# A change to a kernel

A Trainium2 kernel in raw Bass. Each change is traced through the code before it is run; then its result is given, and at the end why.

## The inputs

From the reference program:

~~~python
D_MODEL = 1024
BATCH = 1
SEQ = 512
DEPTH = 1
GRID_W = 64
CTX_LEN = 256
N_HEADS = 8
N_KV_HEADS = 2
HEAD_DIM = 64
GQA_GROUP = N_HEADS // N_KV_HEADS
ATT_WIDTH = N_HEADS * HEAD_DIM
KV_WIDTH = N_KV_HEADS * HEAD_DIM
CONV_WIDTH = D_MODEL - ATT_WIDTH
CONV_GROUPS = 8
CONV_K = 3
WINDOW = 128
BLOCK = 128
ROPE_THETA = 10000.0
N_EXPERTS = 16
EC_CAPACITY_FACTOR = 2
D_EXPERT = 1024
EPS = 1e-6
IN_WIDTH = ATT_WIDTH + 2 * KV_WIDTH + 3 * CONV_WIDTH
SPLIT_POINTS = [ATT_WIDTH, ATT_WIDTH + KV_WIDTH, ATT_WIDTH + 2 * KV_WIDTH,
                ATT_WIDTH + 2 * KV_WIDTH + CONV_WIDTH, ATT_WIDTH + 2 * KV_WIDTH + 2 * CONV_WIDTH]
DEPTH_2 = 2
N_MIXERS = 2
N_POOL_LAYERS = (DEPTH_2 + 1) // 2
N_MLA_LAYERS = DEPTH_2 // 2
POOL_WINDOWS = (2, 4, 8, 16)
N_POOL_GROUPS = len(POOL_WINDOWS)
POOL_GROUP = D_MODEL // N_POOL_GROUPS
N_HEADS_2 = D_MODEL // 128
QK_NOPE = 128
QK_ROPE = 64
QK_HEAD = QK_NOPE + QK_ROPE
V_HEAD = 128
Q_LORA = 3 * D_MODEL // 4
Q_BLOCK = 128
def setup_inputs(seed=0):
    out = dict(first_inputs(seed))
    for name, value in second_inputs(seed + 1).items():
        if name != "x":
            out[name + "_2"] = value
    return out
def setup_inputs(seed=0):
    import zlib
    import numpy as np
    out = dict(_drawn_inputs(seed))
    spreads = {}
    factors = {'ctx': 3.254,
     'b_ada': 4.1,
     'sink': 8.0,
     'g_ffn': 2.806,
     'mla_q_norm_2': 8.0,
     'mla_kv_norm_2': 7.184,
     'mla_q_head_norm_2': 8.0,
     'mla_k_head_norm_2': 8.0}
    for name, (base, spread) in spreads.items():
        noise = np.random.default_rng([zlib.crc32(name.encode()), seed]).standard_normal(out[name].shape)
        drawn = base * np.exp(spread * noise) if base else spread * noise
        out[name] = __import__('jax').numpy.asarray(drawn.astype(out[name].dtype))
    for name, factor in factors.items():
        out[name] = (out[name] * factor).astype(out[name].dtype)
    return out
~~~

## The kernel

This version passes the check below. Parts that the changes do not touch are left out, as marked.

~~~python
from contextlib import ExitStack
import numpy as np
import concourse.bass as bass
from concourse import mybir
F32 = mybir.dt.float32
F32R = mybir.dt.float32r
I32 = mybir.dt.int32
ALU = mybir.AluOpType
ACT = mybir.ActivationFunctionType
AX_X = mybir.AxisListType.X
P = 128
T = 512
C = 256
D = 1024
KD = D // P
H, HD = 8, 64
NB = T // P
E, SLOTS = 16, 64
PAIRS = E // 2
F2 = 2816
KF = F2 // P
HALF_KF = KF // 2
MH, NOPE, ROPE = 8, 128, 64
KQ, KKV = 6, 2
EPS = 1e-6
# ... lines 26 to 32 stand in the diff
          ("kh_nope", 1), ("kh_rope", 1), ("g_final", KD)]
COL, NCOLS = {}, 0
for _n, _k in _names:
    COL[_n] = (NCOLS, _k)
    NCOLS += _k
_tables = [("ident", P), ("turn", P), ("lower", H), ("one_row", 15), ("two_rows", 14), ("slot", SLOTS), ("inv_freq", 1), ("rcount", 15)]
# ... lines 39 to 46 left out
def window_means():
    i, j = np.arange(P)[:, None], np.arange(P)[None, :]
    first, rest, before, low = [], [], [], []
    for w in WINDOWS:
        inside = (i <= j) & (j < i + w)
        count = np.minimum(np.arange(P) + 1, w).astype(np.float32)
        whole = (inside / count - (i == j)).astype(np.float32)
# ... lines 54 to 59 left out
def shape_tables():
# ... lines 61 to 63 left out
    put("ident", np.eye(P))
# ... lines 65 to 76 left out
    put("slot", np.arange(1, SLOTS + 1))
# ... lines 78 to 96 left out
def build(nc, A, out):
    st = ExitStack()
    with st:
        def sem(name):
            return st.enter_context(nc.semaphore(name))
        base = 16512
        def place(name, shape, dt, at):
            return nc.alloc_sbuf_tensor_at(name, shape, dt, offset=base + at)
        def up(n):
            return (n + 31) // 32 * 32
        KB = 1024
        TILE = T * 4
        X0, HH, HL, G = 0, 16 * KB, 32 * KB, 48 * KB
        ST = G + KF * 2 * TILE
        WH = ST + STAGE * WIDE * 4
        WL = WH + 2 * WIDE * 4
        TM = WL + 2 * WIDE * 4
        CO = TM + 11 * TILE
        x = place("x", [P, KD, T], F32, X0)
        hH = place("hH", [P, KD, T], F32R, HH)
        hL = place("hL", [P, KD, T], F32R, HL)
# ... lines 118 to 120 left out
        std = place("std", [P, T], F32, TM)
        rstd = place("rstd", [P, T], F32, TM + TILE)
        ssq = place("ssq", [P, T], F32, TM + 2 * TILE)
        sq = place("sq", [P, 2, T], F32, TM + 3 * TILE)
        hraw = place("hraw", [P, 2, T], F32, TM + 5 * TILE)
        sg = place("sg", [P, 2, T], F32, TM + 7 * TILE)
        gf = place("gf", [P, 2, T], F32, TM + 9 * TILE)
# ... lines 128 to 134 left out
        stat = place("stat", [P, 64], F32, c2 + 544 + 256 + 96)
# ... lines 136 to 155 left out
        ring = place("ring", [P, 2 * RING, 1024], F32, G + 24 * KB)
        xt = place("xt", [P, NB, D], F32, G)
        pos = place("pos", [E, T], F32, HL)
        scan = place("scan", [E, T], F32, HL + 2 * KB)
        work = place("work", [E, 2, T], F32, HL + 4 * KB)
        xs = place("xs", [P, D], F32, G + 16 * KB)
# ... lines 162 to 170 stand in the diff
        pickg = place("pickg", [P, NB, P], F32, G + 22 * KB)
        pickgT = place("pickgT", [P, T], F32, TM + 9 * TILE)
        af = place("af", [P, NB, E], F32, TM + 4 * TILE)
        posT = place("posT", [P, NB, E], F32, TM + 4 * TILE + 256)
        top = place("top", [E, 8, 8], F32, TM + 4 * TILE + 512)
        wr = place("wr", [P, KD, E], F32, c2 + 1408)
# ... lines 177 to 181 left out
        gL = place("gL", [P, KF, T], F32R, G + KF * TILE)
        tokH = place("tokH", [P, NB, D], F32R, G)
        tokL = place("tokL", [P, NB, D], F32R, G + 16 * KB)
# ... lines 185 to 193 left out
        pT2 = [place("pT2a", [P, NB, T], F32, G + 74 * KB), place("pT2b", [P, NB, T], F32, TM)]
        select = place("select", [MH, MH + MH // 2, P], F32, TM + 7 * TILE)
        rstd_q = place("rstd_q", [P, T], F32, TM + 10 * TILE)
        head_std = place("head_std", [MH, T], F32, G + 74 * KB)
        head_rstd = place("head_rstd", [MH, T], F32, G + 76 * KB)
        qsum = [place("qsum_a", [4, T], F32, TM + TILE), place("qsum_b", [4, T], F32, TM + 2 * TILE)]
# ... lines 200 to 203 left out
        V2 = place("V2", [P, NB, D], F32, HL)
        prob2 = place("prob2", [P, 4, T], F32, TM + 7 * TILE)
        cmask = place("cmask", [P, T], F32, TM + 6 * TILE)
# ... lines 207 to 211 left out
        pb = [pair[i // 2][:, 512 * (i % 2):512 * (i % 2) + 512] for i in range(8)]
        def col(name, k=0):
            return cols[:, COL[name][0] + k:COL[name][0] + k + 1]
        def tab(name, n=None):
            a, k = TAB[name]
            return tabs[:, a:a + (n or k)]
# ... lines 218 to 225 left out
        strip_hi, strip_lo, strip_used = sem("strip_hi"), sem("strip_lo"), sem("strip_used")
# ... lines 227 to 238 left out
        p_turned, pt_act, pt_fifth, pv_done = sem("p_turned"), sem("pt_act"), sem("pt_fifth"), sem("pv_done")
        kz_cleared, kz_ready, window_loaded = sem("kz_cleared"), sem("kz_ready"), sem("window_loaded")
        att_hi, att_lo = sem("att_hi"), sem("att_lo")
        logits_summed, wr_scaled, shift_summed, shift_copied = sem("logits_summed"), sem("wr_scaled"), sem("shift_summed"), sem("shift_copied")
        wr_loaded, logits_done, lmax, aff_exp, aff_ready = sem("wr_loaded"), sem("logits_done"), sem("lmax"), sem("aff_exp"), sem("aff_ready")
        aff_turned, top_step, pos_turned, posT_ready = sem("aff_turned"), sem("top_step"), sem("pos_turned"), sem("posT_ready")
# ... lines 245 to 255 stand in the diff
        pos_loaded, mask_loaded, angle, sines = sem("pos_loaded"), sem("mask_loaded"), sem("angle"), sem("sines")
        hq_sq, hq_summed, hq_std, hq_rstd, hq_out = sem("hq_sq"), sem("hq_summed"), sem("hq_std"), sem("hq_rstd"), sem("hq_out")
        kr_cleared, gained, select_loaded, spread = sem("kr_cleared"), sem("gained"), sem("select_loaded"), sem("spread")
        k_made, keyed, v_made, valued = sem("k_made"), sem("keyed"), sem("v_made"), sem("valued")
        qsum_copied, qsum_turned, qstat_step, qstat_std, scale_ready = sem("qsum_copied"), sem("qsum_turned"), sem("qstat_step"), sem("qstat_std"), sem("scale_ready")
        out_stored = sem("out_stored")
# ... lines 262 to 294 left out
        RAW0 = [sum(k for r, k in enumerate(KT[:q]) if not FOLDED[r]) for q in range(12)]
        HI0 = [sum(k for r, k in enumerate(KT[:q]) if r not in (NH2, N1A)) for q in range(12)]
        LO0 = [sum(k for r, k in enumerate(KT[:q]) if IS_SPLIT[r]) for q in range(12)]
# ... lines 298 to 322 left out
        def count(it, before, per, n):
            return before * per + n if it is None else it * per + (before * per + n)
        def shifted(n, it, by=4):
# ... lines 326 to 338 left out
        LAST = (PAIRS - 1) * 24
# ... lines 340 to 343 left out
        def _(sp):
            sp.dma_start(cols[:, :], A["cols"]).then_inc(cols_loaded, 16)
            def ada(a):
                if 4 <= a < 20:
                    sp.wait_ge(ada_used, a - 3)
                elif a >= 20:
                    sp.wait_ge(ada_added, a - 19)
                k, b = (a // 2, a % 2) if a < 16 else (a % 8, a // 8)
                sp.dma_start(adaw[:, a % 4, :], A["w_ada"][k * P:k * P + P, b * 1024:b * 1024 + 1024])\
                  .then_inc(ada_landed[a % 4], 16)
            def strip(n, src, it=None):
                if n >= STAGE:
                    sp.wait_ge(strip_lo, shifted(n - STAGE + 1, it))
                sp.dma_start(stage[:, n % STAGE, 0:width[n]], src).then_inc(strip_landed[n % STAGE], 16)
            def ffn_tiles(n0, f, it):
                for j in range(2):
                    g = j if it is None else it * 2 + j
                    strip(n0 + 2 * j, A["gate"][f][g], it)
                    strip(n0 + 2 * j + 1, A["up"][f][g], it)
            def ffn(n0, f, start=0):
                down = A["down"][f]
                with sp.Fori(start, KF // 2) as i:
                    ffn_tiles(n0, f, i)
                d0 = n0 + 2 * KF
                with sp.Fori(0, KD // 2) as i:
                    for j in range(4):
                        strip(d0 + j, down[i * 4 + j], i)
            for a in range(16):
                ada(a)
                if a == 3:
                    sp.dma_start(x[:, :, :], A["x"].rearrange("p (k t) -> p k t", k=KD)).then_inc(x_loaded, 16)
                    sp.dma_start(tabs[:, :], A["tabs"][:, 0:NTAB]).then_inc(small_loaded, 16)
                if a == 7:
                    strip(W_IN, A["w_in"][0])
                    strip(W_IN + 1, A["w_in"][1])
                if a == 9:
                    sp.dma_start(ctx[:, :, :], A["ctx"].rearrange("p (k t) -> p k t", k=KD)).then_inc(ctx_loaded, 16)
            sp.dma_start(rope[:, :, :], A["rope"].rearrange("p (k t) -> p k t", k=2)).then_inc(small_loaded, 16)
            sp.dma_start(wr[:, :, :], A["w_router"].rearrange("p (k e) -> p k e", k=KD)).then_inc(wr_loaded, 16)
            for n in range(18):
                if n == 6:
                    sp.wait_ge(mod_summed, 2)
                    sp.dma_start(window[:, :], A["window"][:, 0:C + 3 * P]).then_inc(window_loaded, 16)
                    sp.dma_start(window_first[:, :], A["window"][:, C + 3 * P:2 * C + 5 * P]).then_inc(window_loaded, 16)
                if n >= 2:
                    strip(W_IN + n, A["w_in"][n])
                if n < 16:
                    ada(16 + 2 * n)
# ... lines 392 to 420 stand in the diff
                strip(POOL + n, A["pool_w"][POOL_STRIP[n]])
            sp.wait_ge(strip_used, POOL)
            sp.dma_start(band_raw[:, :], A["tabs"][:, NTAB:NTAB + NBAND]).then_inc(band_loaded, 16)
            ffn(FFN2A, 1)
            ffn(FFN1B, 2)
            for n in range(9):
                strip(M_IN + n, A["mla_in"][LAT_ORDER[n]])
                if n == 4:
                    sp.wait_ge(strip_used, M_IN)
                    sp.dma_start(posi[:, :], A["positions"]).then_inc(pos_loaded, 16)
                    sp.dma_start(select[:, :, :], A["select"].rearrange("h (k p) -> h k p", p=P)).then_inc(select_loaded, 16)
            for n in range(2):
                strip(M_K + n, A["kv_up"][n])
            for n in range(12):
                strip(M_Q + n, A["q_up"][Q_ORDER[n]])
            for n in range(2):
                strip(M_V + n, A["kv_up"][2 + n])
            sp.wait_ge(h_lo, LO0[N2B])
            sp.dma_start(cmask[:, :], A["causal"]).then_inc(mask_loaded, 16)
            for n in range(8):
                strip(M_OUT + n, A["mla_out"][n])
            ffn(FFN2B, 3)
            for m in range(KD):
                sp.wait_ge(out_taken, T_FFN2B + KF + m + 1)
                sp.dma_start(out[:, m * T:(m + 1) * T], x[:, m, :]).then_inc(out_stored, 16)
            sp.wait_ge(out_stored, 16 * KD)
# ... lines 447 to 459 left out
        def _(act):
            def hi(n, it=None):
# ... lines 462 to 465 left out
                if FFN1A <= n < FFN1A + 2:
                    act.wait_ge(exp_used, LAST + 18)
                elif FFN1A + 2 <= n < FFN1A + 4 and it is None:
# ... lines 469 to 471 left out
                act.activation(halves(n)[0], stage[:, n % STAGE, 0:width[n]], ACT.Copy).then_inc(strip_hi, 1)
# ... lines 473 to 476 left out
            def root(q, features, at=6):
# ... lines 478 to 492 left out
            def prepare(q, k, src, gain, it=None):
                g = k if it is None else it * 2 + k
                act.wait_ge(ssq_done, shifted(SS0[q] + k, it, 2) if k or it is not None else SS0[q])
                act.activation(sq[:, (SQ0[q] + k) % 2, :], src[:, g, :], ACT.Square).then_inc(sq_done, 1)
                a = COL[gain][0]
                scale = cols[:, a + k:a + k + 1] if it is None else cols[:, bass.ds(it * 2 + (a + k), 1)]
                dst = (nH if q == NQL else hH)[:, g, :]
                act.activation(dst, src[:, g, :], ACT.Copy, scale=scale).then_inc(h_hi, 1)
            def ffn(n0, t0, f, q):
                def inner(tile, it):
# ... lines 503 to 506 left out
                    act.activation(dst, gf[:, tile % 2, :], ACT.Copy).then_inc(g_hi, 1)
# ... lines 508 to 526 left out
                def added(m, it):
# ... lines 528 to 530 left out
                    else:
                        act.wait_ge(ssq_done, shifted(SS0[q1] + m, it, 2) if m or it is not None else SS0[q1])
# ... lines 533 to 558 left out
            for half in range(4):
                act.wait_ge(ada_used, 15 + half // 2)
                act.activation(mod_row[:, half * 512:(half + 1) * 512], pb[half][0:2, :], ACT.Copy).then_inc(mod_rowed, 1)
# ... lines 562 to 568 left out
            for k in range(4):
                act.wait_ge(out_taken, 9 + 3 * k)
                act.activation(catH[:, 4 + k, :], conv[:, k, :], ACT.Copy).then_inc(cat_hi, 1)
            def att_exp(u):
# ... lines 573 to 575 left out
                act.activation(p, p, ACT.Exp, bias=stat[:, 16 + u % 4:17 + u % 4], scale=SCALE1,
                               accum_out=stat[:, 20 + u % 4:21 + u % 4]).then_inc(exp_done, 1)
            def att_turned(u):
# ... lines 579 to 582 left out
                if len(kv_tiles[n]) == 5:
                    act.activation(PT[:, j, 4, a * P:(a + 1) * P], pb[5][:, 0:P], ACT.Copy).then_inc(pt_fifth, 1)
                act.activation(PT[:, j, 0:4, a * P:(a + 1) * P],
                               pb[4 + 2 * (u % 2)][:, :].rearrange("p (k q) -> p k q", k=4), ACT.Copy).then_inc(pt_act, 1)
            def att_out(n):
                act.wait_ge(pv_done, n + 1)
                act.activation(catH[:, 0:4, n * P:(n + 1) * P], pb[7][:, :].rearrange("p (k q) -> p k q", k=4), ACT.Copy)\
                   .then_inc(att_hi, 1)
            for u in range(len(UNITS) + LAG1 + 2):
# ... lines 592 to 595 left out
                if block_at(u - LAG1 - 2) is not None:
# ... lines 597 to 606 left out
            def token_out(k):
                act.wait_ge(x_turned, k + 1)
                act.activation(xt[:, :, k * P:(k + 1) * P], pb[4 + 2 * (k % 2)][:, :].rearrange("p (i f) -> p i f", i=NB), ACT.Copy)\
# ... lines 610 to 619 left out
            act.activation(stat[:, 16:20], pb[7][:, 0:NB], ACT.Sqrt, bias=eps[:, 0:1], scale=1.0 / D).then_inc(std_done, 1)
            act.activation(stat[:, 36:37], eps[:, 0:1], ACT.Exp)
            act.wait_ge(lmax, 2)
            for i in range(NB):
                act.activation(af[:, i, :], af[:, i, :], ACT.Exp, bias=stat[:, 4 + i:5 + i], scale=1.0,
                               accum_out=stat[:, 8 + i:9 + i]).then_inc(aff_exp, 1)
            token_out(KD - 1)
            def tokens_out(it, p):
                act.wait_ge(gathered, count(it, p, 2, 1))
                act.activation(xs[:, 0:512], pb[6][:, :], ACT.Copy).then_inc(xs_act, 1)
            def tokens_turned(it, p):
                act.wait_ge(xs_turned, count(it, p, 2, 1))
                for k in range(4):
                    ins = act.activation(xsT[:, k, :], pb[2][:, k * P:(k + 1) * P], ACT.Identity, bias=mod[:, 24 + k:25 + k],
                                         scale=gain1[:, 16 + k:17 + k])
                ins.then_inc(xsT_act, 1)
            def silu(it, p):
                act.wait_ge(exp_used, count(it, p, 24, 16))
                for half in range(2):
                    act.activation(sil[:, half * 512:(half + 1) * 512], pb[half][:, :], ACT.Silu).then_inc(sil_done, 1)
# ... lines 640 to 650 stand in the diff
                silu(i, 0)
# ... lines 652 to 660 stand in the diff
            act.wait_ge(gain_ready, 7)
            act.wait_ge(exp_used, LAST + 20)
            for k in range(KD):
                act.wait_ge(x_added, (PAIRS - 1) * KD + k + 1)
                act.activation(hH[:, k, :], x[:, k, :], ACT.Copy, scale=both_gains[:, k:k + 1]).then_inc(h_hi, 1)
                act.activation(squares[:, k, :], x[:, k, :], ACT.Square).then_inc(sq_done, 1)
# ... lines 667 to 673 left out
            act.activation(stat[:, 0:4], pb[7][:, 0:NB], ACT.Sqrt, bias=eps[:, 0:1], scale=1.0 / D).then_inc(std_done, 1)
            act.wait_ge(both_step, 2)
            act.activation(stat[:, 12:16], stat[:, 8:12], ACT.Sqrt, bias=eps[:, 0:1], scale=1.0 / D).then_inc(std_done, 1)
# ... lines 677 to 680 left out
            act.activation(stat[:, 0:NB], pb[7][:, 0:NB], ACT.Sqrt, bias=eps[:, 0:1], scale=1.0 / D).then_inc(std_done, 1)
            def token_hi(half):
                act.wait_ge(strip_used, POOL + 2 * half + 2)
                act.wait_ge(rstd_done, NMA + 1)
                for i in range(NB):
                    act.activation(tokH[:, i, 512 * half:512 * half + 512], pb[POOL_BANKS[half][i]][:, :], ACT.Copy,
                                   scale=stat[:, NB + i:NB + i + 1]).then_inc(tok_hi, 1)
# ... lines 688 to 696 left out
            for j in range(9):
                hi(M_IN + j + 2)
                if j == 0:
                    root(NMB, D)
# ... lines 701 to 720 left out
            def key_out(h):
# ... lines 722 to 727 left out
                act.activation(kn[:, h, :], pb[K_BANKS[g][m]][:, :], ACT.Copy).then_inc(keyed, 1)
            def value_out(r):
# ... lines 730 to 734 left out
                act.activation(V2[:, i, 512 * g:512 * g + 512], pb[V_BANKS[i]][:, :], ACT.Copy).then_inc(valued, 1)
            def qsum_out(group):
                act.wait_ge(hq_summed, (15, 21)[group])
                act.activation(qsum[group][:, :], pb[4 + group][0:4, :], ACT.Copy).then_inc(qsum_copied, 1)
# ... lines 739 to 772 left out
            def soft(u):
# ... lines 774 to 776 left out
                act.activation(p, p, ACT.Exp, bias=stat[:, 16 + u % 4:17 + u % 4], scale=q_scale(h, b),
                               accum_out=stat[:, 20 + u % 4:21 + u % 4]).then_inc(exp_done, 1)
            def turn_out(u):
# ... lines 780 to 783 left out
                act.activation(pT2[h % 2][:, 0:b + 1, b * P:(b + 1) * P],
                               pb[2 + u % 2][:, 0:(b + 1) * P].rearrange("p (k q) -> p k q", q=P), ACT.Copy).then_inc(pt_act, 1)
            def head_out(h):
                act.wait_ge(pv_done, NB + h + 1)
                act.activation(oH[:, h, :], pb[4 + h % 2][:, :], ACT.Copy).then_inc(att_hi, 1)
# ... lines 789 to 800 left out
        def _(pe):
# ... lines 802 to 809 left out
            def norm_sum(q, at=6):
# ... lines 811 to 815 left out
                pe.matmul(pb[at][:, 0:WID[q]], ones[:, :], ssq[:, 0:WID[q]], start=True, stop=True).then_inc(norm_summed, 1)
# ... lines 817 to 848 left out
            for s in range(18):
# ... lines 850 to 862 left out
                if s in ROT_AT:
# ... lines 864 to 868 left out
                    pe.matmul(pb[4 + r % 2][:, :], tab("turn"), src, start=True, stop=True).then_inc(turned, 1)
# ... lines 870 to 924 left out
            for u in range(len(UNITS) + LAG1 + 1):
# ... lines 926 to 931 left out
                if block_at(u - LAG1 - 1) is not None:
# ... lines 933 to 945 left out
            def turn_x(k):
                if k >= 2:
                    pe.wait_ge(xt_ready, k - 1)
                for i in range(NB):
                    mm = pe.transpose(pb[4 + 2 * (k % 2)][:, i * P:(i + 1) * P], x[:, k, i * P:(i + 1) * P], tab("ident"))
# ... lines 951 to 966 left out
            for i in range(NB):
                mm = pe.transpose(pb[5][0:E, i * P:(i + 1) * P], af[:, i, :], tab("ident"))
            mm.then_inc(aff_turned, 1)
            pe.wait_ge(top_step, 20)
            for i in range(NB):
                mm = pe.transpose(pb[5][:, i * E:(i + 1) * E], pos[:, i * P:(i + 1) * P], tab("ident", E)[0:E, :])
            mm.then_inc(pos_turned, 1)
            pe.wait_ge(xt_ready, 8)
            def gather(it, p):
                pe.wait_ge(pick_ready, count(it, p, 1, 1))
# ... lines 977 to 981 left out
            def turn_tokens(it, p):
                for half, copied in enumerate((xs_act, xs_dve)):
                    pe.wait_ge(copied, count(it, p, 1, 1))
                    for k in range(4):
                        c = (4 * half + k) * P
                        mm = pe.transpose(pb[2 + half][:, k * P:(k + 1) * P], xs[:, c:c + P], tab("ident"))
# ... lines 988 to 1000 stand in the diff
                        pe.wait_ge(xsT_act, count(it, p, 1, 1))
# ... lines 1002 to 1012 stand in the diff
                        scatter(it, p - 1, 2 * k - 4)
                        scatter(it, p - 1, 2 * k - 3)
            def turn_hidden(it, p):
                for half in range(2):
                    pe.wait_ge(hid_done, count(it, p, 2, half + 1))
                    for k in range(4):
                        c = (4 * half + k) * P
                        mm = pe.transpose(pb[half][:, k * P:(k + 1) * P], hid[:, c:c + P], tab("ident"))
                    mm.then_inc(hid_turned, 1)
            def down(it, p):
                for k in range(8):
                    if k == 0:
# ... lines 1025 to 1046 stand in the diff
            with pe.Fori(0, PAIRS - 1) as i:
                gather(i, 1)
                turn_hidden(i, 0)
                turn_tokens(i, 1)
                down(i, 0)
                gate_up(i, 1)
                pe.wait_ge(x_added, count(i, 0, KD, KD))
            turn_hidden(None, PAIRS - 1)
            down(None, PAIRS - 1)
            for k in range(3):
                scatter(None, PAIRS - 1, k)
            pe.wait_ge(strip_lo, FFN1A + 2)
            for k in range(KD):
# ... lines 1060 to 1064 left out
                if k + 3 < KD:
                    scatter(None, PAIRS - 1, k + 3)
# ... lines 1067 to 1177 left out
            def turn(r, src):
# ... lines 1179 to 1186 left out
                pe.matmul(pb[7 - r % 2][:, :], tab("turn"), src, start=True, stop=True).then_inc(turned, 1)
# ... lines 1188 to 1335 left out
        def _(dve):
            def lo(n, it=None):
# ... lines 1338 to 1342 left out
                dve.tensor_tensor(low, stage[:, n % STAGE, 0:w], high, ALU.subtract).then_inc(strip_lo, 1)
# ... lines 1344 to 1347 left out
            def add(q, k, it=None, src=None):
# ... lines 1349 to 1351 left out
                dve.tensor_tensor(ssq[:, 0:w], ssq[:, 0:w], sq[:, (SQ0[q] + k) % 2, 0:w] if src is None else src, ALU.add).then_inc(ssq_done, 1)
# ... lines 1353 to 1355 left out
            def norm_low(q, src, gain, high, low, shift=None):
                w = WID[q]
                dve.wait_ge(rstd_done, q + 1)
                for k in range(KT[q] + 1):
                    if k < KT[q]:
                        if q or k >= 2:
                            dve.wait_ge(h_hi, HI0[q] + max(k - 1, 0))
                            dve.wait_ge(h_lo, LO0[q] + (max(k - 1, 0) if low is not None else 0))
# ... lines 1364 to 1374 left out
            def lowered(q, k, src, gain, it=None):
                g = k if it is None else it * 2 + k
                a = COL[gain][0]
                scale = cols[:, a + k:a + k + 1] if it is None else cols[:, bass.ds(it * 2 + (a + k), 1)]
                high, low = (nH, nL) if q == NQL else (hH, hL)
                dve.wait_ge(h_hi, shifted(HI0[q] + k + 1, it, 2))
                dve.scalar_tensor_tensor(out=low[:, g, :], in0=src[:, g, :], scalar=scale, in1=high[:, g, :],
                                         op0=ALU.mult, op1=ALU.subtract).then_inc(h_lo, 1)
# ... lines 1383 to 1417 left out
            for j, at in ((0, 0), (1, 48)):
                dve.tensor_tensor(mod[:, at:at + 16], pb[7][:, j:32:2], bias, ALU.add).then_inc(mod_ready, 1)
# ... lines 1420 to 1487 left out
            for k in range(4):
                dve.wait_ge(cat_hi, k + 1)
                dve.tensor_tensor(catL[:, 4 + k, :], conv[:, k, :], catH[:, 4 + k, :], ALU.subtract).then_inc(cat_lo, 1)
# ... lines 1491 to 1523 left out
            def att_low(n):
                dve.wait_ge(att_hi, n + 1)
                dve.tensor_tensor(catL[:, 0:4, n * P:(n + 1) * P], pb[7][:, :].rearrange("p (k q) -> p k q", k=4),
                                  catH[:, 0:4, n * P:(n + 1) * P], ALU.subtract).then_inc(att_lo, 1)
# ... lines 1528 to 1594 left out
            dve.wait_ge(pos_turned, 1)
# ... lines 1596 to 1601 left out
            def picks(it, p, weighted):
                for k in range(NB):
                    for j in range(2):
                        e = slice(2 * p + j, 2 * p + j + 1) if it is None else bass.ds(it * 2 + (2 * p + j), 1)
                        o = (pickg if weighted else pick)[:, k, 64 * j:64 * j + 64]
                        if weighted:
                            ins = dve.tensor_scalar(o, tab("slot"), posT[:, k, e], af[:, k, e], ALU.is_equal, ALU.mult)
                        else:
                            ins = dve.tensor_scalar(o, tab("slot"), posT[:, k, e], stat[:, 20 + k:21 + k], ALU.is_equal, ALU.mult)
                ins.then_inc(pickg_ready if weighted else pick_ready, 1)
            def tokens_out(it, p):
                dve.wait_ge(gathered, count(it, p, 2, 2))
                dve.tensor_copy(xs[:, 512:1024], pb[7][:, :]).then_inc(xs_dve, 1)
            def tokens_turned(it, p):
                dve.wait_ge(xs_turned, count(it, p, 2, 2))
# ... lines 1617 to 1620 left out
            def hidden(it, p):
                for half in range(2):
                    dve.wait_ge(sil_done, count(it, p, 2, half + 1))
                    c = half * 512
                    dve.tensor_tensor(hid[:, c:c + 512], sil[:, c:c + 512], pb[2 + half][:, :], ALU.mult).then_inc(hid_done, 1)
            def hidden_turned(it, p):
# ... lines 1627 to 1634 stand in the diff
                                             op0=ALU.mult, op1=ALU.add).then_inc(x_added, 1)
                    if it is None:
                        if k:
# ... lines 1638 to 1643 stand in the diff
            with dve.Fori(0, PAIRS - 1) as i:
                dve.wait_ge(gathered, count(i, 0, 2, 2))
                picks(i, 1, False)
                hidden(i, 0)
                tokens_out(i, 1)
# ... lines 1649 to 1658 stand in the diff
                dve.scalar_tensor_tensor(out=hL[:, k, :], in0=x[:, k, :], scalar=both_gains[:, k:k + 1], in1=hH[:, k, :],
                                         op0=ALU.mult, op1=ALU.subtract).then_inc(h_lo, 1)
            lo(FFN1A)
            lo(FFN1A + 1)
            expert_out(None, PAIRS - 1)
            both(KD - 1)
            for k in (KD - 2, KD - 1):
                add(NFIN, k, src=squares[:, k, :])
            lo(FFN1A + 2)
            for k in range(KD):
                gain = final_squared[:, k:k + 1]
                if k == 0:
                    dve.tensor_scalar(ssq_final[:, :], squares[:, 0, :], gain, None, ALU.mult).then_inc(final_added, 1)
                else:
                    dve.wait_ge(final_added, k)
                    dve.scalar_tensor_tensor(out=ssq_final[:, :], in0=squares[:, k, :], scalar=gain, in1=ssq_final[:, :],
# ... lines 1675 to 1689 left out
            for r, column in enumerate((r12, r1)):
                for i in range(NB):
                    dve.tensor_scalar(sq[:, r, i * P:(i + 1) * P], tab("ident"), column[:, i:i + 1], None, ALU.mult).then_inc(both_step, 1)
# ... lines 1693 to 1700 left out
            def ffn(n0, t0, f, q):
                def inner(tile, it):
# ... lines 1703 to 1711 left out
                    g = tile if it is None else it * 2 + tile
                    dve.tensor_tensor(gL[:, g, :], gf[:, s, :], gH[:, g, :], ALU.subtract).then_inc(g_lo, 1)
# ... lines 1714 to 1767 left out
            def token_lo(half):
                dve.wait_ge(rstd_done, NMA + 1)
                for i in range(NB):
                    dve.wait_ge(tok_hi, NB * half + i + 1)
                    dve.scalar_tensor_tensor(out=tokL[:, i, 512 * half:512 * half + 512], in0=pb[POOL_BANKS[half][i]][:, :],
                                             scalar=stat[:, NB + i:NB + i + 1], in1=tokH[:, i, 512 * half:512 * half + 512],
                                             op0=ALU.mult, op1=ALU.subtract).then_inc(tok_lo, 1)
# ... lines 1775 to 1794 left out
            def angles_turns():
# ... lines 1796 to 1798 left out
                dve.tensor_scalar(ang[:, :], posf[:, :], tab("inv_freq"), None, ALU.mult).then_inc(angle, 1)
# ... lines 1800 to 1921 left out
            for u in range(MH * NB + LAG + 3):
# ... lines 1923 to 1929 left out
                if head_at(u - LAG - 3) is not None:
                    h = head_at(u - LAG - 3)
                    dve.wait_ge(att_hi, NB + h + 1)
                    dve.tensor_tensor(oL[:, h, :], pb[4 + h % 2][:, :], oH[:, h, :], ALU.subtract).then_inc(att_lo, 1)
            residual(M_OUT, T_MOUT, N2B, lambda m: ones[:, 0:1], "ffn2b")
            ffn(*ffns[3])
def kernel(**inputs):
# ... lines 1937 to 1946 left out
    def strips(w, per=1, halves=1):
# ... lines 1948 to 1968 left out
    experts = _np.concatenate([_np.stack(by_tile[:2], 2).reshape(PAIRS, 16, P, 2, 1024), by_tile[2]], 1)
# ... lines 1970 to 2018 left out
~~~

## The check

Each version is built for the chip and then run in the instruction-level simulator with its race detector on. The run must end, and the outputs must be finite and agree with the reference within bounds. A version can fail by a data race, a semaphore race, a deadlock, NaN or inf, wrong values, a read of memory that it has not written, or a refusal by the build. The simulator fills memory that was never written with NaN and refuses most reads of bytes that still belong to an earlier tile.

## Change 1, to the kernel above

~~~diff
--- before.py
+++ after.py
@@ -26,7 +26,7 @@
 MASKED = -1e30
 STAGE = 4
 WIDE = HALF_KF * P
-RING = 12
+RING, SPARE = 12, 4
 _names = [("c", KD), ("cctx", KD), ("b_ada", 48), ("g_mix", KD), ("g_ffn", KD), ("conv_w", 12), ("sink", H),
           ("ffn1a", KD), ("ffn2a", KD), ("ffn1b", KD), ("ffn2b", KD), ("mixa", KD), ("mixb", KD),
           ("pool_scale", KD), ("q_norm", KQ), ("kv_norm", KKV), ("qh_nope", 1), ("qh_rope", 1),
@@ -162,9 +162,14 @@
         xsT = place("xsT", [P, KD, P], F32, HH)
         sil = place("sil", [P, 1024], F32, HH + 4 * KB)
         hid = place("hid", [P, 1024], F32, HH + 8 * KB)
-        firstH = place("firstH", [P, 2, KD * P], F32R, G + 56 * KB)
-        firstL = place("firstL", [P, 2, KD * P], F32R, G + 64 * KB)
-        squares = place("squares", [P, KD, T], F32, G + 72 * KB)
+        firstH = place("firstH", [P, 2, KD * P], F32R, G + 24 * KB)
+        firstL = place("firstL", [P, 2, KD * P], F32R, G + 32 * KB)
+        squares = place("squares", [P, KD, T], F32, G + 40 * KB)
+        spare = [place(f"spare{i}", [P, 2, 1024], F32, at) for i, at in enumerate((G + 120 * KB, HL + 8 * KB, TM + 5 * TILE, HL))]
+        yH = place("yH", [P, D], F32R, G + 16 * KB)
+        yL = place("yL", [P, D], F32R, TM)
+        pickT = place("pickT", [P, T], F32R, TM + 10 * TILE)
+        slot_gate = stat[:, 28:29]
         ssq_final = place("ssq_final", [P, T], F32, G + 4 * KB)
         hidT = place("hidT", [P, 8, P], F32, HH + 12 * KB)
         pick = place("pick", [P, NB, P], F32, G + 20 * KB)
@@ -245,11 +250,13 @@
         x_turned, xt_ready = sem("x_turned"), sem("xt_ready")
         exp_landed = [sem(f"exp_landed{i}") for i in range(RING)]
         exp_used = sem("exp_used")
+        spare_landed = [sem(f"spare_landed{i}") for i in range(SPARE)]
         pick_ready, pickg_ready, pg_turned, pgT_ready = sem("pick_ready"), sem("pickg_ready"), sem("pg_turned"), sem("pgT_ready")
         gathered, xs_act, xs_dve, xs_turned = sem("gathered"), sem("xs_act"), sem("xs_dve"), sem("xs_turned")
         xsT_act, xsT_dve, sil_done, hid_done = sem("xsT_act"), sem("xsT_dve"), sem("sil_done"), sem("hid_done")
         hid_turned, hidT_act, hidT_dve = sem("hid_turned"), sem("hidT_act"), sem("hidT_dve")
-        y_act, y_dve, scattered, x_added = sem("y_act"), sem("y_dve"), sem("scattered"), sem("x_added")
+        y_high, y_low, scattered, x_added = sem("y_high"), sem("y_low"), sem("scattered"), sem("x_added")
+        one_hot = sem("one_hot")
         final_added, both_step, both_spread = sem("final_added"), sem("both_step"), sem("both_spread")
         band_loaded, band_ready = sem("band_loaded"), sem("band_ready")
         tok_hi, tok_lo, pooled = sem("tok_hi"), sem("tok_lo"), sem("pooled")
@@ -392,29 +399,39 @@
                     ada(17 + 2 * n)
             for n in range(8):
                 strip(W_OUT + n, A["w_out"][n])
-            def experts(d, it):
-                w = 2 * (d % RING)
-                sp.dma_start(ring[:, w:w + 2, :], A["experts"][it, d].rearrange("p (e f) -> p e f", e=2)).then_inc(exp_landed[d % RING], 16)
+            def experts(d, it, slot):
+                w = 2 * slot
+                sp.dma_start(ring[:, w:w + 2, :], A["experts"][it, d].rearrange("p (e f) -> p e f", e=2)).then_inc(exp_landed[slot], 16)
+            def spare_tile(i):
+                sp.dma_start(spare[i][:, :, :], A["experts"][0, RING + i].rearrange("p (e f) -> p e f", e=2)).then_inc(spare_landed[i], 16)
             sp.wait_ge(pv_done, NB)
             sp.wait_ge(pt_act, 32)
             sp.wait_ge(att_lo, NB)
             sp.wait_ge(cat_lo, 4)
             for d in range(8):
-                experts(d, 0)
+                experts(d, 0, d)
             sp.wait_ge(strip_lo, FFN1A)
             sp.wait_ge(strip_used, FFN1A)
             for d in range(8, RING):
-                experts(d, 0)
-            with sp.Fori(0, PAIRS - 1) as i:
-                for d in range(24):
-                    sp.wait_ge(exp_used, i * 24 + (d + 1))
-                    experts((d + RING) % 24, i + (d + RING) // 24)
-            for d in range(8):
-                sp.wait_ge(exp_used, LAST + d + 1)
-                experts(d + RING, PAIRS - 1)
-            for d in range(4):
-                sp.wait_ge(exp_used, LAST + RING + d + 1)
-                sp.dma_start(ring[:, 2 * d:2 * d + 2, :], A["experts"][PAIRS - 1, 20 + d].rearrange("p (e f) -> p e f", e=2)).then_inc(exp_landed[d], 16)
+                experts(d, 0, d)
+            spare_tile(0)
+            spare_tile(1)
+            spare_tile(2)
+            sp.wait_ge(pos_turned, 1)
+            spare_tile(3)
+            def slot_of(d):
+                return (d - SPARE) % RING
+            for t in range(RING):
+                d = t + RING + SPARE
+                sp.wait_ge(exp_used, t + 1)
+                experts(d % 24, d // 24, slot_of(d))
+            with sp.Fori(0, PAIRS - 2) as i:
+                for d in range(4, 28):
+                    sp.wait_ge(exp_used, i * 24 + (24 + d - RING + 1))
+                    experts(d % 24, i + (1 + d // 24), slot_of(d))
+            for d in range(4, 24):
+                sp.wait_ge(exp_used, LAST + d - RING + 1)
+                experts(d, PAIRS - 1, slot_of(d))
             ffn_tiles(FFN1A, 0, None)
             ffn(FFN1A, 0, start=1)
             for n in range(4):
@@ -640,11 +657,14 @@
             def hidden_turned(it, p):
                 act.wait_ge(hid_turned, count(it, p, 2, 1))
                 act.activation(hidT[:, 0:4, :], pb[0][:, :].rearrange("p (k s) -> p k s", k=4), ACT.Copy).then_inc(hidT_act, 1)
+            def slot_gates(it, p):
+                act.wait_ge(pg_turned, count(it, p, 1, 1))
+                act.activation(pickgT[:, :], pb[6][:, :], ACT.Copy, accum_out=slot_gate).then_inc(pgT_ready, 1)
             def expert_out(it, p):
                 act.wait_ge(exp_used, count(it, p, 24, 24))
-                act.activation(xs[:, 0:512], pb[4][:, :], ACT.Copy).then_inc(y_act, 1)
-                act.wait_ge(pg_turned, count(it, p, 1, 1))
-                act.activation(pickgT[:, :], pb[6][:, :], ACT.Copy).then_inc(pgT_ready, 1)
+                act.wait_ge(pgT_ready, count(it, p, 1, 1))
+                for half in range(2):
+                    act.activation(yH[:, half * 512:(half + 1) * 512], pb[4 + half][:, :], ACT.Copy, scale=slot_gate).then_inc(y_high, 1)
             tokens_out(None, 0)
             tokens_turned(None, 0)
             with act.Fori(0, PAIRS - 1) as i:
@@ -652,9 +672,11 @@
                 tokens_out(i, 1)
                 hidden_turned(i, 0)
                 tokens_turned(i, 1)
+                slot_gates(i, 0)
                 expert_out(i, 0)
             silu(None, PAIRS - 1)
             hidden_turned(None, PAIRS - 1)
+            slot_gates(None, PAIRS - 1)
             hi(FFN1A)
             hi(FFN1A + 1)
             expert_out(None, PAIRS - 1)
@@ -988,13 +1010,24 @@
                     mm.then_inc(xs_turned, 1)
             def scatter(it, p, k):
                 if k == 0:
-                    pe.wait_ge(pgT_ready, count(it, p, 1, 1))
-                    pe.wait_ge(y_act, count(it, p, 1, 1))
-                if k == 4:
-                    pe.wait_ge(y_dve, count(it, p, 1, 1))
+                    pe.wait_ge(one_hot, count(it, p, 1, 1))
+                if k % 4 == 0:
+                    pe.wait_ge(y_low, count(it, p, 2, 1 + k // 4))
                 if k >= 2:
                     pe.wait_ge(x_added, count(it, p, KD, k - 1))
-                pe.matmul(pb[7 - k % 2][:, :], xs[:, k * P:(k + 1) * P], pickgT[:, :], start=True, stop=True).then_inc(scattered, 1)
+                pe.matmul(pb[7 - k % 2][:, :], yH[:, k * P:(k + 1) * P], pickT[:, :], start=True, stop=False)
+                pe.matmul(pb[7 - k % 2][:, :], yL[:, k * P:(k + 1) * P], pickT[:, :], start=False, stop=True).then_inc(scattered, 1)
+            def weights_of(it, p, d):
+                if it is None and p == 0 and RING <= d < 16:
+                    pe.wait_ge(spare_landed[d - RING], 16)
+                    return spare[d - RING]
+                if it is None and p == 0 and d < RING:
+                    pe.wait_ge(exp_landed[d], 16)
+                    return ring[:, 2 * d:2 * d + 2, :]
+                slot = (d - SPARE) % RING
+                loads = (1 if d < 12 else 2) if slot < 8 else (0 if d < 4 else 1)
+                pe.wait_ge(exp_landed[slot], count(it, p, 32, 16 * loads))
+                return ring[:, 2 * slot:2 * slot + 2, :]
             def gate_up(it, p):
                 for k in range(KD):
                     if k == 0:
@@ -1002,11 +1035,11 @@
                         pe.wait_ge(xsT_dve, count(it, p, 1, 1))
                     for g in range(2):
                         d = 2 * k + g
-                        pe.wait_ge(exp_landed[d % RING], count(it, p, 16 * 24 // RING, 16 * (d // RING + 1)))
+                        w = weights_of(it, p, d)
                         for half in range(2):
                             for j in range(2):
                                 mm = pe.matmul(pb[2 * g + half][64 * j:64 * j + 64, :], xsT[:, k, 64 * j:64 * j + 64],
-                                               ring[:, 2 * (d % RING) + j, half * 512:(half + 1) * 512],
+                                               w[:, j, half * 512:(half + 1) * 512],
                                                start=(k == 0), stop=(k == KD - 1))
                         mm.then_inc(exp_used, 1)
                     if it is not None and 2 <= k < 6:
@@ -1025,22 +1058,18 @@
                         pe.wait_ge(hidT_act, count(it, p, 1, 1))
                     if k == 4:
                         pe.wait_ge(hidT_dve, count(it, p, 1, 1))
-                    d = 16 + k
-                    if it is None and k >= 4:
-                        d = k - 4
-                        pe.wait_ge(exp_landed[d], 16 * (24 // RING * PAIRS + 1))
-                    else:
-                        pe.wait_ge(exp_landed[d % RING], count(it, p, 16 * 24 // RING, 16 * (d // RING + 1)))
+                    w = weights_of(it, p, 16 + k)
                     for half in range(2):
                         for j in range(2):
                             mm = pe.matmul(pb[4 + half][64 * j:64 * j + 64, :], hidT[:, k, 64 * j:64 * j + 64],
-                                           ring[:, 2 * (d % RING) + j, half * 512:(half + 1) * 512],
+                                           w[:, j, half * 512:(half + 1) * 512],
                                            start=(k == 0), stop=(k == 7))
                     mm.then_inc(exp_used, 1)
-                pe.wait_ge(pickg_ready, count(it, p, 1, 1))
-                for k in range(NB):
-                    mm = pe.transpose(pb[6][:, k * P:(k + 1) * P], pickg[:, k, :], tab("ident"))
-                mm.then_inc(pg_turned, 1)
+                    if k == 5:
+                        pe.wait_ge(pickg_ready, count(it, p, 1, 1))
+                        for i in range(NB):
+                            mm = pe.transpose(pb[6][:, i * P:(i + 1) * P], pickg[:, i, :], tab("ident"))
+                        mm.then_inc(pg_turned, 1)
             gather(None, 0)
             turn_tokens(None, 0)
             gate_up(None, 0)
@@ -1627,8 +1656,11 @@
                 dve.wait_ge(hid_turned, count(it, p, 2, 2))
                 dve.tensor_copy(hidT[:, 4:8, :], pb[1][:, :].rearrange("p (k s) -> p k s", k=4)).then_inc(hidT_dve, 1)
             def expert_out(it, p):
-                dve.wait_ge(exp_used, count(it, p, 24, 24))
-                dve.tensor_copy(xs[:, 512:1024], pb[5][:, :]).then_inc(y_dve, 1)
+                for half in range(2):
+                    dve.wait_ge(y_high, count(it, p, 2, half + 1))
+                    at = slice(half * 512, half * 512 + 512)
+                    dve.scalar_tensor_tensor(out=yL[:, at], in0=pb[4 + half][:, :], scalar=slot_gate, in1=yH[:, at],
+                                             op0=ALU.mult, op1=ALU.subtract).then_inc(y_low, 1)
                 for k in range(KD):
                     dve.wait_ge(scattered, count(it, p, KD, k + 1))
                     dve.scalar_tensor_tensor(out=x[:, k, :], in0=pb[7 - k % 2][:, :], scalar=mod[:, 40 + k:41 + k], in1=x[:, k, :],
@@ -1638,6 +1670,9 @@
                             both(k - 1)
                         if k >= 2:
                             add(NFIN, k - 2, src=squares[:, k - 2, :])
+            def one_hots(it, p):
+                dve.wait_ge(pgT_ready, count(it, p, 1, 1))
+                dve.tensor_scalar(pickT[:, :], pickgT[:, :], 0.0, None, ALU.is_gt).then_inc(one_hot, 1)
             picks(None, 0, False)
             tokens_out(None, 0)
             tokens_turned(None, 0)
@@ -1649,10 +1684,12 @@
                 hidden_turned(i, 0)
                 tokens_turned(i, 1)
                 picks(i, 0, True)
+                one_hots(i, 0)
                 expert_out(i, 0)
             hidden(None, PAIRS - 1)
             hidden_turned(None, PAIRS - 1)
             picks(None, PAIRS - 1, True)
+            one_hots(None, PAIRS - 1)
             clear(NFIN)
             def both(k):
                 dve.wait_ge(h_hi, HI0[NFIN] + k + 1)
~~~

### Trace

1. Hunks in order.
   - `SPARE = 4` is added.
   - `firstH`, `firstL` and `squares` move to G+24K, G+32K and G+40K. New placements are `spare[0..3]`, `yH`, `yL`, `pickT` and `slot_gate` = `stat[:,28]`.
   - New semaphores are `spare_landed`, `y_high`, `y_low` and `one_hot`.
   - SP gets a new order of expert loads with `slot_of(d) = (d-4)%12`.
   - ACT: `slot_gates` writes `pickgT` and the row sum, and `expert_out` writes `yH`.
   - PE: scatter becomes two F32R matmuls. `weights_of` picks the weight buffer. The `pickg` transposes move to k == 5 of `down`.
   - DVE: `yL` comes from banks 4 and 5, and `one_hots` writes `pickT`.

2. Addresses, relative to base. G = 48K and TILE = 2K. ST = G + 22·2·2K = G+88K = 136K. WH = ST+22K = 158K, WL = 169K, TM = 180K, CO = 202K. Ring slot s covers G+24K+8K·s to G+32K+8K·s. Slot 8 is therefore ST+0..8K, slot 9 is ST+8..16K, slot 10 is ST+16..24K and slot 11 is ST+24..32K. The line placing `stage` is left out, but ST reserves exactly `STAGE * WIDE * 4` = 22K for it. Slots 8 to 10 thus lie over `stage`.

3. Are the ring counts right for the first pairs? In pair 0, d = 0..11 fill slots 0..11. For t = 0, d = 16 goes to slot 0 after `exp_used` 1. For t = 8, d = 24 (pair 1, d 0) goes to slot 8 after 9, which is the use of d = 8. For t = 11, slot 11 is refilled after 12. In the Fori with i = 0, d = 4 goes to slot 0 after 17, the use of pair 0's d = 16. Then d = 12 goes to slot 8 after 25, the use of pair 1's d = 0, and d = 24 goes to slot 8 after 37, the use of d = 12. Each wait equals the use of the previous holder.

4. Do the PE's landed counts match? In pair 0, d = 16 on slot 0 expects 32 and is its second load. In pair 1, d = 4 on slot 0 expects 32+16 = 48 and is the third; d = 16 expects 64. On slot 8, pair 1's d = 0 expects 32 (second) and d = 12 expects 48 (third). Pair 2's d = 0 expects 64 (fourth). One slot never has two loads in flight, since each refill waits for a use that itself waited for the landing. The counts hold.

5. The last pair, LAST = 168. SP runs `for d in range(4, 24)` with `sp.wait_ge(exp_used, LAST + d - RING + 1)`. At d = 4 the wait is 161, pair 6's d = 16, correct. At d = 12 it is LAST+1, filling slot 8. At d = 15 it is LAST+4, filling slot 11. At d = 16 it is LAST+5, slot 0. At d = 23 it is LAST+12, slot 7. For the expert loads themselves every wait is right.

6. What does SP issue next, and what guards it? The next line is `ffn_tiles(FFN1A, 0, None)`, which calls `strip`. Its only wait is `sp.wait_ge(strip_lo, shifted(n - STAGE + 1, it))`. SP has already passed `sp.wait_ge(strip_lo, FFN1A)`, so the first four strips, needing FFN1A-3 to FFN1A, pass at once. They write `stage[:, n % STAGE, 0:width[n]]` in all four stage positions, starting at ST, ST+5.5K, ST+11K and ST+16.5K.

7. Who still reads those bytes at `exp_used` = LAST+12? In the last pair, `gate_up` uses d = 12 from slot 8, d = 13 from slot 9, d = 14 from slot 10 and d = 15 from slot 11. Those uses post LAST+13 to LAST+16. SP's greatest `exp_used` wait in the new code is LAST+12. The removed loop `sp.wait_ge(exp_used, LAST + RING + d + 1)` ended at LAST+16, and that wait also protected the stage area. It has gone with the block.

8. Can another chain close the gap? ACT's `act.wait_ge(exp_used, LAST + 18)` sits in `hi` and guards the split of the strip after it landed, not SP's DMA into `stage`. `strip_used` is not waited on in `strip`. SP's later instructions come after the writes. Nor does the landing of d = 12..14 help: PE waits on `exp_landed`, while SP never waits for PE's reads of them. The strip DMAs can even overlap the expert DMAs writing slots 8 to 10, because the DMA page of the Trainium skill says two DMAs on one queue are not ordered in completion. The gap stays open: a DMA write to ST+0..4K and PE reads of slot 8 have no order between them.

9. Are the spares safe? spare0 (168..176K) covers the tail of WH and part of WL. It follows `strip_used >= FFN1A` and `strip_lo`. spare3 at HL covers `pos`, `scan` and `work`, and waits for `pos_turned`. spare1 (HL+8..16K) and spare2 (TM+10..18K) avoid the routing buffers at HL+0..8K and TM+8..9K. Some earlier users of those bytes are in left-out lines.

10. `yH` shares `xs` (G+16..20K). ACT writes it after `exp_used` 24 of the pair, and on PE the `turn_tokens` of the next pair precedes `down`, so the old `xs` reads are over. `yL` (TM..TM+4K) stops short of `ssq`. `pickT` (TM+20..22K) follows `pickgT` (TM+18..20K).

11. Does bank 6 have an overlap? The `pickg` transposes write it at k = 5, after `xs_act` was awaited. Scatter k = 1 writes bank 6 only after scatter k = 0 took `one_hot`, which follows `pgT_ready`. Banks 4 and 5 are read by ACT and then by DVE behind `y_high`: DVE may read bank 4 while ACT reads bank 5, which are different banks. For the arithmetic, the row sum of a one-hot row times gate gives the gate, and an empty slot gives zero in both factors. `scalar_tensor_tensor` has one PSUM tensor input. All of that is legal.

12. The moved `squares` sits on slots 2 and 3, whose last users are d = 18 and 19 (LAST+19, LAST+20). ACT waits LAST+20 before writing. `firstH` and `firstL` sit on slots 0 and 1, done at LAST+18, which matches the wait in `hi`.

13. Weighing: the missing order between the FFN1A strips and the last pair's d = 12..14 is present on every schedule, and wrong values would only be its consequence. No deadlock or build fault was found ahead of it. The race detector should report the `stage` write against the `ring` accesses first.

Verdict before the run: it fails with a data race (chance of passing: 5 in 100).

### Result

The version failed with a data race.

~~~text
RaceCondition: Single-core race (core 0)
WRITE(stage_52) without proper synchronization with prior op WRITE(ring_87) that updates exp_landed9 to 240, but this WRITE only waited on exp_landed9 >= 224. Both are SDMA packets (numbered per (queue, engine) ring, over the whole run, in the order their producers registered them): prior is packets on HWDGE queue of SP (qSPDynamicHW) engines 0,1,2,3,4,5,6,7,8,9,10,11,12,13,14,15 (#263 on engine 0); current is packets on HWDGE queue of SP (qSPDynamicHW) engines 0,1,2,3,4,5,6,7,8,9,10,11,12,13,14,15 (#274 on engine 0): same ring (engine 0), but no packet from #263 up to (not including) #274 car [cut]
Prior Instruction I-574 :  SP DMACopy wait:S[exp_used]>=170 out=[dt.float32@ring_87_set+18432:[[24576, 128], [1, 2048]]] in=[dt.float32@in_experts_set+47448064:[[2048, 128], [1, 2048]]] queue=qSPDynamicHW mode=Copy oob_is_err=True cce_op=AluOpType.bypass single_packet=False ant_dge_precooked=True  update:S[exp_landed9]+=16
Current Instruction I-596 :  SP DMACopy wait:S[strip_lo]>=23 out=[dt.float32@stage_52_set+2816:[[5632, 128], [1, 1024]]] in=[dt.float32@in_gate0_set:[[1024, 128], [1, 1024]]] queue=qSPDynamicHW mode=Copy oob_is_err=True cce_op=AluOpType.bypass single_packet=False ant_dge_precooked=True  update:S[strip_landed2]+=16
~~~

## Trying a fix

Steps 6 to 8 found this fault. Load I-574 is d = 13 in slot 9 (`exp_used` 170, `exp_landed9` 240), at ST+8K to ST+16K. Strip I-596 writes ST+11K to ST+15K, behind only `strip_lo` 23 and `exp_landed9` 224. The message is cut after the ring clause. A wait for LAST+16 before the first strip restores the removed guard.

~~~diff
--- before.py
+++ after.py
@@ -433,4 +433,5 @@
                 sp.wait_ge(exp_used, LAST + d - RING + 1)
                 experts(d, PAIRS - 1, slot_of(d))
+            sp.wait_ge(exp_used, LAST + 16)
             ffn_tiles(FFN1A, 0, None)
             ffn(FFN1A, 0, start=1)
~~~

The count LAST+16 means that PE awaited the landings of d = 12 to 15 and finished reading them, so every strip write over slots 8 to 10 is ordered. All expert loads are issued before the wait and PE needs no FFN1A strip to reach it, so no deadlock arises. What remains is a later fault hidden by this one: the moved `squares`, `firstH` and `firstL` also meet `gH` and `gL`, and some of their users are left out. Chance of passing: 85 in 100.

The patched version passed the check.

The run confirms that the strips need the wait; the patched version was not run on a chip. It cures the fault and undoes no other line. LAST+15 would cover slots 8 to 10, since slot 11 lies past `stage`; the patch gives up loading the first strips beside those reads. The forecast's remark on `gH` rests on a left-out placement; the pass shows no fault there.

## Why change 1 failed

The deciding rule comes from the message, and the DMA page of the Trainium skill agrees: sharing a queue does not order a later DMA's write after an earlier DMA's write. Before the change, slots 8 to 11 last held d = 8 to 11, and the removed tail waited up to LAST+16, so the strips followed both the landings and the reads. A chip would be harmed too, since a strip can overwrite weights before PE reads them.

The trace in hindsight. The verdict was right. Steps 5 to 8 decided it, and they hold. Step 8 also named the overlap of strip and expert DMAs, which is the reported pair. Step 2 rested on the left-out `stage` placement; the reported collision supports it. Step 9 left earlier users of the spare areas open, and the pass of the patched version settles them for the check, as it does steps 10 to 12. The strip write against PE's later reads is a second race that the message does not name; the same wait closes it.

To carry over. When a change rotates a ring's slot assignment, recompute the last user of every slot that overlaps another buffer, and check that the next writer waits for that use. The final wait of a refill loop covers the slots being refilled, not slots filled earlier and still unread.
